# A change to a kernel

A Trainium2 kernel in Tile. Each change is traced through the code before it is run; then its result is given, and at the end why.

## The inputs

From the reference program:

~~~python
D_MODEL = 1024
BATCH = 1
SEQ = 512
DEPTH = 1
GRID_W = 64
N_META = 16
NA_HEADS = 8
NA_HEAD_DIM = 64
NA_WIN_ROWS = 8
NA_WIN_COLS = 16
DIFF_HEADS = 4
DIFF_HEAD_DIM = 64
NA_WIDTH = NA_HEADS * NA_HEAD_DIM
DIFF_WIDTH = DIFF_HEADS * 2 * DIFF_HEAD_DIM
N_BRANCH = 2
IN_SPLITS = (NA_WIDTH, NA_WIDTH, NA_WIDTH, DIFF_WIDTH, DIFF_WIDTH, DIFF_WIDTH, D_MODEL, D_MODEL)
IN_COLS = sum(IN_SPLITS)
D_FF = -(-(8 * D_MODEL) // (3 * 256)) * 256
Q_BLOCK = 128
ROPE_THETA = 10000.0
NORM_EPS = 1e-6
SUBLN_EPS = 1e-5
kernel_name = "hybrid_natten_diffattn_gated_block"
_drawn_inputs = setup_inputs
def setup_inputs(seed: int = 0) -> dict:
    key = jax.random.key(seed)
    ks = jax.random.split(key, 20)
    f32 = jnp.float32
    def nrm(k, shape, scale):
        return jax.random.normal(k, shape, f32) * scale
    return {
        "x": nrm(ks[0], (BATCH, SEQ, D_MODEL), 1.0),
        "meta_tokens": nrm(ks[1], (N_META, D_MODEL), 1.0),
        "mix_norm": 1.0 + nrm(ks[2], (DEPTH, D_MODEL), 0.02),
        "w_in": nrm(ks[3], (DEPTH, D_MODEL, IN_COLS), D_MODEL ** -0.5),
        "na_rpb": nrm(ks[4], (DEPTH, NA_HEADS, 2 * NA_WIN_ROWS - 1, 2 * NA_WIN_COLS - 1), 0.1),
        "lambda_q1": nrm(ks[5], (DEPTH, DIFF_HEAD_DIM), 0.1),
        "lambda_k1": nrm(ks[6], (DEPTH, DIFF_HEAD_DIM), 0.1),
        "lambda_q2": nrm(ks[7], (DEPTH, DIFF_HEAD_DIM), 0.1),
        "lambda_k2": nrm(ks[8], (DEPTH, DIFF_HEAD_DIM), 0.1),
        "diff_subln": 1.0 + nrm(ks[9], (DEPTH, 2 * DIFF_HEAD_DIM), 0.02),
        "w_na_out": nrm(ks[10], (DEPTH, NA_WIDTH, D_MODEL), NA_WIDTH ** -0.5),
        "w_diff_out": nrm(ks[11], (DEPTH, DIFF_WIDTH, D_MODEL), DIFF_WIDTH ** -0.5),
        "w_o": nrm(ks[12], (DEPTH, D_MODEL, D_MODEL), D_MODEL ** -0.5),
        "ffn_norm": 1.0 + nrm(ks[13], (DEPTH, D_MODEL), 0.02),
        "w_gate": nrm(ks[14], (DEPTH, D_MODEL, D_FF), D_MODEL ** -0.5),
        "w_up": nrm(ks[15], (DEPTH, D_MODEL, D_FF), D_MODEL ** -0.5),
        "w_down": nrm(ks[16], (DEPTH, D_FF, D_MODEL), D_FF ** -0.5),
        "final_norm": 1.0 + nrm(ks[17], (D_MODEL,), 0.02),
    }
def setup_inputs(seed=0):
    import zlib
    import numpy as np
    out = dict(_drawn_inputs(seed))
    spreads = {}
    factors = {'mix_norm': 3.299,
     'na_rpb': 8.0,
     'lambda_q1': 8.0,
     'lambda_k2': 3.286,
     'diff_subln': 5.661,
     'ffn_norm': 3.968,
     'final_norm': 2.868}
    for name, (base, spread) in spreads.items():
        noise = np.random.default_rng([zlib.crc32(name.encode()), seed]).standard_normal(out[name].shape)
        drawn = base * np.exp(spread * noise) if base else spread * noise
        out[name] = __import__('jax').numpy.asarray(drawn.astype(out[name].dtype))
    for name, factor in factors.items():
        out[name] = (out[name] * factor).astype(out[name].dtype)
    return out
~~~

## The kernel

This version passes the check below. Parts that the changes do not touch are left out, as marked.

~~~python
import math
from contextlib import ExitStack
import numpy as np
import concourse.bass as bass
import concourse.tile as tile
from concourse import mybir
from concourse.masks import make_identity
F32 = mybir.dt.float32
F32R = mybir.dt.float32r
I32 = mybir.dt.int32
AF = mybir.ActivationFunctionType
ALU = mybir.AluOpType
AX = mybir.AxisListType
PSUM = bass.MemoryType.PSUM
P = 128
D = 1024
KT = D // P
T = 512
NMETA = 16
LT = T + NMETA
HALF = LT // 2
GRID_W = 64
ROWS = T // GRID_W
NCH = 4
CB = GRID_W // NCH
D_FF = 2816
NF = D_FF // P
EPS = 1e-6
SUB_EPS = 1e-5
LAM_INIT = 0.8 - 0.6 * math.exp(-0.3 * 0)
KCOL = [0, 128, 272, 400]
MCOL = 256
NA_RANGE = [(0, 272), (0, 400), (128, 528), (256, 528)]
NA_CHUNKS = [[0, 1], [0, 1, 2], [1, 2, 3], [2, 3]]
BM_OFF = [0, 272, 672, 1072]
BM_W = 1344
NEG = -1.0e30
POOL_MOD, POOL_SET = 2, ()
FILL_A = 1.4
WARM = 3
FILL_B = 1.4
class Kernel:
    def __init__(self, tc, aps):
        self.tc = tc
        self.nc = tc.nc
        self.a = aps
        self.slot = 0
        self.pend = {}
        self.credit = 0.0
# ... lines 50 to 66 left out
        self.wemit = 0
# ... lines 68 to 70 left out
    def wload(self, i, parts=1):
        src, nk = self.pieces[i]
        raw = self.wp.tile([P, 8, P], F32, name="wraw", tag="wraw", bufs=3)
        self.wraw[i] = raw
        h = nk // parts
        return [lambda k=k: self.nc.sync.dma_start(raw[:, k:k + h], src[:, k:k + h])
                for k in range(0, nk, h)]
    def wsplit(self, i, parts=1, eng=None):
        nc = self.nc
        nk = self.pieces[i][1]
        raw = self.wraw.pop(i)
        hi = self.wp.tile([P, 8, P], F32R, name="whi", tag="whi", bufs=2)
        lo = self.wp.tile([P, 8, P], F32R, name="wlo", tag="wlo", bufs=2)
        if eng is None:
            eng = nc.gpsimd if 3 <= i < 40 and i % POOL_MOD in POOL_SET else nc.vector
        h = nk // parts
        for k in range(0, nk, h):
            nc.scalar.copy(hi[:, k:k + h], raw[:, k:k + h])
            eng.tensor_tensor(out=lo[:, k:k + h], in0=raw[:, k:k + h], in1=hi[:, k:k + h].bitcast(F32),
                              op=ALU.subtract)
        self.wt[i] = (hi, lo)
    def wnext(self):
        i = self.wtake
        for j in range(i, min(i + 4, len(self.pieces))):
            if j not in self.wt and j not in self.wraw and j >= self.wemit:
                for d in self.wload(j):
                    d()
                self.wemit = j + 1
        for j in range(i, min(i + 2, len(self.pieces))):
            if j in self.wraw:
                self.wsplit(j)
        self.wtake += 1
        return self.wt.pop(i)
    def mm3(self, outs, wh, wl, rhs, start, stop):
        nc = self.nc
        n = len(outs)
        for i in range(n):
            nc.tensor.matmul(outs[i], wh, rhs[i][0], start=start, stop=False)
        for i in range(n):
            nc.tensor.matmul(outs[i], wh, rhs[i][1], start=False, stop=False)
        for i in range(n):
            nc.tensor.matmul(outs[i], wl, rhs[i][0], start=False, stop=stop)
    def pj(self, name):
        return self.pjp.tile([P, T], F32, name=name, tag="pj")
    def split(self, hi, lo, src):
        self.nc.scalar.copy(hi, src)
        self.nc.vector.tensor_sub(lo, src, hi.bitcast(F32))
    def rsqrt(self, ms, eps, by=None):
        nc = self.nc
        p, n = ms.shape[0], ms.shape[1]
        m = self.sm.tile([P, 8], F32, name="rs_m", tag="rs_m", bufs=2)[:p, :n]
        t = self.sm.tile([P, 8], F32, name="rs_t", tag="rs_t", bufs=2)[:p, :n]
        y = self.sm.tile([P, 8], I32, name="rs_y", tag="rs_y", bufs=2)[:p, :n]
        if by is None:
            nc.vector.tensor_scalar(out=m, in0=ms, scalar1=eps, scalar2=None, op0=ALU.add)
        else:
            nc.vector.scalar_tensor_tensor(out=m, in0=by, scalar=eps, in1=ms, op0=ALU.mult, op1=ALU.add)
        nc.vector.tensor_scalar(out=y, in0=m.bitcast(I32), scalar1=1, scalar2=None,
                                op0=ALU.logical_shift_right)
        nc.vector.tensor_scalar(out=y, in0=y, scalar1=-1, scalar2=0x5F3759DF, op0=ALU.mult, op1=ALU.add)
        y = y.bitcast(F32)
        for _ in range(3):
            nc.vector.scalar_tensor_tensor(out=t, in0=y, scalar=-0.5, in1=y, op0=ALU.mult, op1=ALU.mult)
            nc.vector.tensor_tensor(out=t, in0=t, in1=m, op=ALU.mult)
            nc.vector.scalar_tensor_tensor(out=y, in0=t, scalar=1.5, in1=y, op0=ALU.add, op1=ALU.mult)
        return y
    def mean_sq(self, ps, sqs, w, n, ones):
        for c in range(n):
            for i, sq in enumerate(sqs):
                self.nc.tensor.matmul(ps[:w, c:c + 1], sq[:, c * w:(c + 1) * w], ones[:, 0:1],
                                      start=i == 0, stop=i == len(sqs) - 1)
    def diag(self, dst, y, w, n):
        self.nc.vector.tensor_tensor(out=dst, in0=self.ident[:w, :w].unsqueeze(1).to_broadcast([w, n, w]),
                                     in1=y.unsqueeze(2).to_broadcast([w, n, w]), op=ALU.mult)
    def fill(self, us):
        self.credit += us
        while self.credit > 0:
            c = next(self.stream, None)
            if c is None:
                self.credit = 0.0
                return
            self.credit -= c
    def drain_until(self, cond):
        while not cond():
            self.credit -= next(self.stream)
    def setup(self):
        nc, a = self.nc, self.a
        cp, at = self.cp, self.attn
# ... lines 159 to 162 left out
        vec = cp.tile([P, 25], F32, name="vec")
        nc.gpsimd.dma_start(vec, a["vec"])
        self.g1, self.g2, self.g3 = vec[:, 0:8], vec[:, 8:16], vec[:, 16:24]
        A1 = self.A1
        self.xh = A1.tile([P, KT, LT], F32R, name="xh")
        self.xl = A1.tile([P, KT, LT], F32R, name="xl")
        xr = []
        for tag in ("ath", "atl"):
            xb = at.tile([P, 4, LT], F32, name="xr", tag=tag, bufs=1)
            xr += [xb[:, i] for i in range(4)]
        w0 = self.wload(0, 2)
        self.wemit = 1
# ... lines 175 to 179 left out
        wz = at.tile([P, T], F32, name="wz", tag="o", bufs=2)
        nc.vector.memset(wz, 0.0)
        pz = self.pj("pz")
        for _ in range(WARM):
            nc.tensor.matmul(pz, wz[:, :P], wz, start=True, stop=True)
        self.wsplit(0, 2)
        for k in range(KT):
            nc.scalar.activation(self.xh[:, k], xr[k], AF.Copy, scale=self.g1[:, k:k + 1])
            nc.vector.scalar_tensor_tensor(out=self.xl[:, k], in0=xr[k],
                                           scalar=self.g1[:, k:k + 1], in1=self.xh[:, k].bitcast(F32),
                                           op0=ALU.mult, op1=ALU.subtract)
        sa = at.tile([P, LT], F32, name="sa", tag="w", bufs=2)
        ssq = at.tile([P, LT], F32, name="ssq", tag="w", bufs=2)
        nc.gpsimd.tensor_tensor(out=sa, in0=xr[0], in1=xr[0], op=ALU.mult)
        for k in (1, 2):
            sq = at.tile([P, LT], F32, name="sq", tag="e", bufs=3)
# ... lines 196 to 198 left out
        for k in (4, 5, 6, 7):
            sq = at.tile([P, LT], F32, name="sq", tag="e", bufs=3)
            nc.scalar.activation(sq, xr[k], AF.Square)
            nc.vector.tensor_tensor(out=ssq, in0=ssq, in1=sq, op=ALU.add)
        self.ssq = (sa, ssq)
        self.ones_d = cp.tile([P, 1], F32, name="ones_d")
        nc.gpsimd.memset(self.ones_d, 1.0 / D)
        self.ones_h = cp.tile([P, 1], F32, name="ones_h")
        nc.gpsimd.memset(self.ones_h, 1.0 / P)
        self.ones = cp.tile([P, P], F32, name="ones")
        nc.gpsimd.memset(self.ones, 1.0)
        self.ident = cp.tile([P, P], F32, name="ident")
        make_identity(nc, self.ident)
        self.cos = self.attn.tile([P, LT], F32, name="cos")
        self.sin = self.attn.tile([P, LT], F32, name="sin")
        nc.gpsimd.dma_start(self.cos, a["rope"][0])
        nc.gpsimd.dma_start(self.sin, a["rope"][1])
        lv = self.sm.tile([P, 4, 64], F32, name="lv")
        nc.gpsimd.dma_start(lv, a["lam"].partition_broadcast(P))
        self.mask = at.tile([P, 3, 48], F32, name="mask")
        nc.gpsimd.dma_start(self.mask, a["mask"])
        self.aM = [at.tile([P, T], F32R, name=f"aM{i}") for i in range(2)]
        self.VM = [at.tile([P, 2, P], F32R, name=f"VM{i}") for i in range(2)]
        for t in self.aM + self.VM:
            nc.gpsimd.memset(t.bitcast(F32), 0.0)
        self.gs = cp.tile([P, 1], F32, name="gs")
        nc.gpsimd.tensor_scalar(out=self.gs, in0=vec[:, 24:25], scalar1=1.0 - LAM_INIT,
                                scalar2=None, op0=ALU.mult)
        self.lv = lv
        self.R = A1.tile([P, LT], F32, name="R")
        self.na = 0
        self.nv = 0
    def stats(self, later):
        nc = self.nc
        W = 88
        ms = self.pj("ms")
        self.mean_sq(ms, self.ssq, W, 6, self.ones_d)
        y = self.rsqrt(ms[:W, 0:6], EPS)
        yield 1.3
        dg = self.attn.tile([P, LT], F32, name="dg", tag="e", bufs=3)
        self.diag(dg[:W].rearrange("p (c q) -> p c q", c=6), y, W, 6)
        yield 2.0
        for i in range(2):
            s = slice(i * HALF, (i + 1) * HALF)
            rp = self.pj("rp")
            nc.tensor.matmul(rp[:, :HALF], self.ones[:W], dg[:W, s], start=True, stop=True)
            nc.scalar.copy(self.R[:, s], rp[:, :HALF])
            nc.vector.tensor_tensor(out=self.cos[:, s], in0=self.cos[:, s], in1=self.R[:, s], op=ALU.mult)
            nc.vector.tensor_tensor(out=self.sin[:, s], in0=self.sin[:, s], in1=self.R[:, s], op=ALU.mult)
        for fn in later:
            fn()
        lt = self.sm.tile([P, 2, 64], F32, name="lt")
        le = self.sm.tile([P, 2], F32, name="le")
        self.nlam = self.cp.tile([P, 1], F32, name="nlam")
        for i in range(2):
            nc.vector.tensor_tensor_reduce(out=lt[:, i], in0=self.lv[:, 2 * i], in1=self.lv[:, 2 * i + 1],
                                           scale=1.0, scalar=0.0, op0=ALU.mult, op1=ALU.add,
                                           accum_out=le[:, i:i + 1])
        nc.scalar.activation(le, le, AF.Exp)
        nc.vector.tensor_tensor(out=self.nlam, in0=le[:, 1:2], in1=le[:, 0:1], op=ALU.subtract)
        nc.vector.tensor_scalar(out=self.nlam, in0=self.nlam, scalar1=-LAM_INIT, scalar2=None, op0=ALU.add)
        yield 1.0
    def dense_full(self, name, outs):
        wh, wl = self.wnext()
        ps = [self.pj(name + "0"), self.pj(name + "1")]
        outs += [p[:, :HALF] for p in ps]
        for k in range(KT):
            self.mm3(outs, wh[:, k], wl[:, k],
                     [(self.xh[:, k, i * HALF:(i + 1) * HALF], self.xl[:, k, i * HALF:(i + 1) * HALF])
                      for i in range(2)], k == 0, k == KT - 1)
            if k < KT - 1:
                yield 0.7
    def dense_real(self, name, outs):
        wh, wl = self.wnext()
        ps = self.pj(name)
        outs.append(ps)
        o = v2(ps)
        for k in range(KT):
            self.mm3([o], wh[:, k], wl[:, k], [(rcols(self.xh[:, k]), rcols(self.xl[:, k]))],
                     k == 0, k == KT - 1)
            if k < KT - 1:
                yield 0.65
    def gate_block(self, dst, between=None):
        o = []
        n = 0
        for c in self.dense_real("pg", o):
            yield c
            n += 1
            if n == 4 and between is not None:
                yield from between
        self.nc.vector.tensor_tensor(out=v2(dst), in0=v2(o[0]), in1=rcols(self.R), op=ALU.mult)
        yield 0.65
    def stack_q(self, qhl, st):
        nc = self.nc
        for c in range(2):
            r = slice(64 * c, 64 * c + 64)
            qs = self.attn.tile([P, T], F32R, name="qs", tag="qs", bufs=3)
            nc.sync.dma_start(qs.bitcast(F32)[0:64], qhl.bitcast(F32)[r, 0])
            nc.sync.dma_start(qs.bitcast(F32)[64:128], qhl.bitcast(F32)[r, 1])
            st["q"].append(qs)
    def stack_k(self, khl, st):
        nc = self.nc
        for c in range(2):
            r = slice(64 * c, 64 * c + 64)
            kd = self.attn.tile([P, 2, LT], F32R, name="kd", tag="kd", bufs=3)
            nc.sync.dma_start(kd.bitcast(F32)[0:64], khl.bitcast(F32)[r])
            nc.sync.dma_start(kd.bitcast(F32)[64:128], khl.bitcast(F32)[r])
            st["k"].append(kd)
    def v_dense(self, st):
        nc = self.nc
        outs = []
        yield from self.dense_full("pv", outs)
        vt = self.stg.tile([P, LT], F32, name="vt", tag="vt", bufs=1)
        for i in range(2):
            s = slice(i * HALF, (i + 1) * HALF)
            nc.vector.tensor_tensor(out=vt[:, s], in0=outs[i], in1=self.R[:, s], op=ALU.mult)
        st["vt"] = vt
        yield 0.7
    def v_transpose(self, st, diff):
        nc = self.nc
        vt = st["vt"]
        tp = self.tp.tile([P, T], F32, name="tpv", tag="tp")
        for c in range(NCH):
            nc.tensor.transpose(tp[:, c * P:(c + 1) * P], vt[:, KCOL[c]:KCOL[c] + P], self.ident)
        vhl = self.attn.tile([P, 8, P], F32R, name="vhl", tag="vhl", bufs=2)
        vm = self.VM[self.nv % 2]
        self.nv += 1
        if diff:
            vh, vl = vhl[:, 0:4], vhl[:, 4:8]
            tv = tp.rearrange("p (c e) -> p c e", c=4)
            self.split(vh, vl, tv)
        else:
            tv = tp.rearrange("p (c e) -> p c e", c=8)
            self.split(vhl[:, :, 0:64], vhl[:, :, 64:128], tv)
        yield 0.45
        mp = self.tp.tile([P, T], F32, name="mpv", tag="tp")
        nc.tensor.transpose(mp[0:NMETA, :P], vt[:, MCOL:MCOL + NMETA], self.ident)
        if diff:
            nc.scalar.copy(vm[0:16, 0], mp[0:16, :P])
            nc.vector.tensor_sub(vm[64:80, 0], mp[0:16, :P], vm[0:16, 0].bitcast(F32))
            nc.scalar.copy(vm[32:48, 0], vm[0:16, 0].bitcast(F32))
        else:
            mv = mp[0:16, :P].rearrange("p (h e) -> p h e", h=2)
            nc.scalar.copy(vm[0:16, :, 0:64], mv)
            nc.vector.tensor_sub(vm[0:16, :, 64:128], mv, vm[0:16, :, 0:64].bitcast(F32))
            nc.scalar.copy(vm[32:48], vm[0:16].bitcast(F32))
        st["v"] = vhl
        st["vm"] = vm
        yield 0.1
    def rope(self, raw, hl, cos, sin, n):
        nc = self.nc
        sw = self.attn.tile([P, LT], F32, name="sw", tag="sw", bufs=2)
        for i in range(4):
            j = i ^ 1
            nc.sync.dma_start(sw[32 * i:32 * i + 32, :n], raw[32 * j:32 * j + 32, :n])
        shp = (lambda t: v2(t)) if n == T else (lambda t: t)
        nc.vector.tensor_tensor(out=shp(raw[:, :n]), in0=shp(raw[:, :n]), in1=cos, op=ALU.mult)
        nc.vector.tensor_tensor(out=shp(sw[:, :n]), in0=shp(sw[:, :n]), in1=sin, op=ALU.mult)
        nc.vector.tensor_tensor(out=raw[:, :n], in0=raw[:, :n], in1=sw[:, :n], op=ALU.add)
        self.split(hl[:, 0], hl[:, 1], raw[:, :n])
    def k_dense(self, u, st, diff, defer=None):
        nc = self.nc
        outs = []
        yield from self.dense_full("pk", outs)
        khl = self.stg.tile([P, 2, LT], F32R, name="khl", tag="khl", bufs=1)
        raw = self.stg.tile([P, LT], F32, name="raw", tag="raw", bufs=2)
        for i in range(2):
            s = slice(i * HALF, (i + 1) * HALF)
            if diff:
                nc.scalar.copy(raw[:, s], outs[i])
            else:
                nc.vector.tensor_tensor(out=raw[:, s], in0=outs[i], in1=self.R[:, s], op=ALU.mult)
        def rest():
            if diff:
                self.rope(raw, khl, self.cos, self.sin, LT)
            else:
                self.split(khl[:, 0], khl[:, 1], raw)
            self.stack_k(khl, st)
        if defer is None:
            rest()
        else:
            defer.append(rest)
        yield 0.7
    def q_dense(self, u, st, diff, defer=None):
        nc = self.nc
        outs = []
        yield from self.dense_real("pq", outs)
        ps = outs[0]
        qhl = self.stg.tile([P, 2, T], F32R, name="qhl", tag="qhl", bufs=1)
        raw = self.stg.tile([P, LT], F32, name="raw", tag="raw", bufs=2)[:, :T]
        if diff:
            nc.scalar.activation(raw, ps, AF.Copy, scale=0.125)
        else:
            nc.vector.scalar_tensor_tensor(out=v2(raw), in0=v2(ps), scalar=0.125, in1=rcols(self.R),
                                           op0=ALU.mult, op1=ALU.mult)
        def rest():
            if diff:
                self.rope(raw, qhl, rcols(self.cos), rcols(self.sin), T)
            else:
                self.split(qhl[:, 0], qhl[:, 1], raw)
            self.stack_q(qhl, st)
            st["ready"] = True
        if defer is None:
            rest()
        else:
            defer.append(rest)
        yield 0.65
    def at_tiles(self, st):
        st["ath"] = self.attn.tile([P, NCH, T], F32R, name="ath", tag="ath", bufs=1)
        st["atl"] = self.attn.tile([P, NCH, T], F32R, name="atl", tag="atl", bufs=1)
        st["mp"] = self.mp.tile([P, T], F32, name="mp", tag="mp")
    def meta_evac(self, mp, third):
        nc = self.nc
        am = self.aM[self.na % 2]
        self.na += 1
        nc.scalar.copy(am[0:16], mp[0:16])
        nc.vector.tensor_sub(am[32:48], mp[0:16], am[0:16].bitcast(F32))
        if third:
            nc.scalar.copy(am[64:80], am[0:16].bitcast(F32))
        return am
    def d_scores(self, h, st, s):
        nc, at = self.nc, self.attn
        b, c = s // 2, s % 2
        q = slice(b * P, (b + 1) * P)
        if s == 0:
            st["l1"] = self.sm.tile([P, 4], F32, name="l1", tag="l1", bufs=2)
        if c == 0:
            st["l"] = self.sm.tile([P, 2], F32, name="l", tag="l", bufs=4)
            st["e"] = []
        l = st["l"]
        sc = self.sp.tile([P, 2, 512], F32, name="s", tag="s")
# ... lines 430 to 434 left out
        m = self.sm.tile([P, 1], F32, name="m", tag="m", bufs=4)
        nc.vector.tensor_reduce(out=m, in_=sc[:, :, :HALF], op=ALU.max, axis=AX.XY, negate=True)
        e = at.tile([P, LT], F32, name="e", tag="e", bufs=3)
# ... lines 438 to 440 left out
        if c == 1:
            r = self.sm.tile([P, 1], F32, name="r", tag="r", bufs=4)
# ... lines 443 to 446 left out
            w = at.tile([P, LT], F32, name="w", tag="w", bufs=2)
            nc.vector.scalar_tensor_tensor(out=w, in0=e, scalar=r, in1=st["e"][0], op0=ALU.mult, op1=ALU.add)
            self.at_slot(2, lambda: self.d_transpose(h, st, b, w))
    def d_transpose(self, h, st, b, w):
# ... lines 451 to 455 left out
        tp = self.tp.tile([P, T], F32, name="tp", tag="tp")
# ... lines 457 to 463 left out
    def d_pv(self, h, st, am):
# ... lines 465 to 471 left out
        o = self.attn.tile([P, T], F32, name="o", tag="o", bufs=2)
        nc.scalar.copy(o, pv)
        sq = self.attn.tile([P, LT], F32, name="sqh", tag="e", bufs=3)
        nc.scalar.activation(sq[:, :T], o, AF.Square)
        self.at_slot(1, lambda: self.d_norm1(h, st, o, sq))
    def d_norm1(self, h, st, o, sq):
        ms = self.pj("msh")
        self.mean_sq(ms, [sq[:, :T]], P, 4, self.ones_h)
        y = self.rsqrt(ms[:, 0:4], SUB_EPS, st["l1"])
        dg = self.attn.tile([P, LT], F32, name="dg", tag="e", bufs=3)
        self.diag(dg[:, :T].rearrange("p (c q) -> p c q", c=4), y, P, 4)
        self.at_slot(1, lambda: self.d_norm2(h, o, dg))
    def d_norm2(self, h, o, dg):
        nc = self.nc
        rp = self.pj("rph")
        nc.tensor.matmul(rp, self.ones, dg[:, :T], start=True, stop=True)
        nc.vector.scalar_tensor_tensor(out=self.od[:, h], in0=o, scalar=self.gs[:, 0:1], in1=rp,
                                       op0=ALU.mult, op1=ALU.mult)
    def build_bm(self, head):
        nc, a = self.nc, self.a
        tt = self.attn.tile([P, ROWS, 48], F32, name="toep", tag="toep", bufs=1)
        nc.gpsimd.dma_start(tt, a["rpb"][head])
        bm = self.attn.tile([P, BM_W], F32, name="bm", tag="bm", bufs=2)
# ... lines 495 to 507 left out
    def n_scores(self, u, st, s):
        nc, at = self.nc, self.attn
# ... lines 510 to 514 left out
        if b % 2 == 0:
            st["sc"] = self.sp.tile([P, 2, 512], F32, name="s", tag="s")
# ... lines 517 to 519 left out
        e = at.tile([P, LT], F32, name="en", tag="e", bufs=3)
        m = self.sm.tile([P, 1], F32, name="m", tag="m", bufs=4)
        l = self.sm.tile([P, 2], F32, name="l", tag="l", bufs=4)
# ... lines 523 to 527 left out
        w = at.tile([P, LT], F32, name="w", tag="w", bufs=2)
        nc.vector.tensor_scalar(out=w[:, :n], in0=e[:, :n], scalar1=l[:, 1:2], scalar2=None, op0=ALU.mult)
        self.at_slot(2, lambda: self.n_transpose(u, st, hd, b, w))
    def n_transpose(self, u, st, hd, b, w):
# ... lines 532 to 536 left out
        tp = self.tp.tile([P, T], F32, name="tp", tag="tp")
# ... lines 538 to 548 left out
    def n_pv(self, u, st, hd, am, ath, atl):
# ... lines 550 to 558 left out
        if hd == 0:
            st["on"] = self.attn.tile([P, T], F32, name="on", tag="o", bufs=2)
        on = st["on"]
        r = slice(64 * hd, 64 * hd + 64)
        tmp = self.attn.tile([P, LT], F32, name="otmp", tag="e", bufs=3)
        nc.scalar.copy(tmp[r, :T], pv[64:128])
        nc.vector.tensor_tensor(out=on[r], in0=pv[0:64], in1=tmp[r, :T], op=ALU.add)
        if hd == 1:
            self.split(self.onh[:, u], self.onl[:, u], on)
            if u == 3:
                st["done"] = True
    def at_slot(self, d, fn):
        self.pend.setdefault(self.slot + d, []).append(fn)
    def dense_unit(self, i):
        diff = i % 2 == 0
        u = i // 2
        st = self.sts[i]
        st.update(q=[], k=[])
        yield from self.k_dense(u, st, diff)
        yield from self.q_dense(u, st, diff)
        yield from self.v_dense(st)
        yield from self.gate_block(self.gates[:, i], self.v_transpose(st, diff))
    def dense_first(self):
        st = self.sts[0]
        st.update(q=[], k=[])
        later = []
        yield from self.k_dense(0, st, True, later)
        yield from self.q_dense(0, st, True, later)
        g = self.stats(later)
        for n, c in enumerate(self.v_dense(st)):
            if n in (2, 5):
                next(g)
            if n == 6:
                next(g)
        yield from self.gate_block(self.gates[:, 0], self.v_transpose(st, True))
    def stream_a(self):
        for i in range(1, 8):
            while self.cur < i - 1:
                yield None
            yield from self.dense_unit(i)
        while self.cur < 7:
            yield None
        self.sstg.close()
        X2 = self.sM2.enter_context(self.tc.tile_pool(name="M2", bufs=1, side="right"))
        self.m2 = X2.tile([P, KT, T], F32, name="m2")
        for m in range(8):
            yield from self.gate_block(self.m2[:, m])
        yield from self.diff_out()
    def diff_out(self):
# ... lines 608 to 610 left out
        odh = self.attn.tile([P, NCH, T], F32R, name="odh", tag="ath", bufs=1)
        odl = self.attn.tile([P, NCH, T], F32R, name="odl", tag="atl", bufs=1)
# ... lines 613 to 625 left out
    def run(self):
        tc, nc, a = self.tc, self.nc, self.a
        es = ExitStack()
        self.cp = es.enter_context(tc.tile_pool(name="cp", bufs=1))
        self.sm = es.enter_context(tc.tile_pool(name="sm", bufs=1))
        self.wp = es.enter_context(tc.tile_pool(name="wp", bufs=1))
        sA2 = ExitStack()
        A2 = sA2.enter_context(tc.tile_pool(name="A2", bufs=1))
        self.od = A2.tile([P, 4, T], F32, name="od")
        self.onh = A2.tile([P, 4, T], F32R, name="onh")
        self.onl = A2.tile([P, 4, T], F32R, name="onl")
        self.gates = A2.tile([P, 8, T], F32, name="gates")
        sA1 = ExitStack()
        self.A1 = sA1.enter_context(tc.tile_pool(name="A1", bufs=1))
        sat = ExitStack()
        self.attn = sat.enter_context(tc.tile_pool(name="attn", bufs=1))
        self.sstg = ExitStack()
        self.stg = self.sstg.enter_context(tc.tile_pool(name="stg", bufs=1, side="right"))
        self.sM2 = ExitStack()
        sps = ExitStack()
        self.pjp = sps.enter_context(tc.tile_pool(name="pjp", bufs=3, space=PSUM))
        self.tp = sps.enter_context(tc.tile_pool(name="tp", bufs=2, space=PSUM))
        self.mp = sps.enter_context(tc.tile_pool(name="mp", bufs=1, space=PSUM))
        self.sp = sps.enter_context(tc.tile_pool(name="sp", bufs=1, space=PSUM))
# ... lines 650 to 654 left out
        for _ in self.dense_first():
# ... lines 656 to 679 left out
        for _ in self.stream:
# ... lines 681 to 687 left out
    def phase_b(self, sA2):
        tc, nc, a = self.tc, self.nc, self.a
        with ExitStack() as top:
            self.pjp = top.enter_context(tc.tile_pool(name="pjb", bufs=8, space=PSUM))
            X = top.enter_context(tc.tile_pool(name="X", bufs=1, side="right"))
            x1 = X.tile([P, KT, T], F32, name="x1")
            bt = top.enter_context(tc.tile_pool(name="bt", bufs=1, side="right"))
            sX = ExitStack()
            XG = sX.enter_context(tc.tile_pool(name="XG", bufs=1, side="right"))
            xgh = XG.tile([P, KT, T], F32R, name="xgh")
            xgl = XG.tile([P, KT, T], F32R, name="xgl")
# ... lines 699 to 701 left out
            M = sM.enter_context(tc.tile_pool(name="M", bufs=1))
            mh = M.tile([P, KT, T], F32R, name="mh")
            ml = M.tile([P, KT, T], F32R, name="ml")
# ... lines 705 to 719 left out
            ssq = bt.tile([P, T], F32, name="ssq2", tag="ssq", bufs=1)
            for m in range(KT):
# ... lines 722 to 725 left out
                nc.vector.tensor_tensor(out=x1[:, m], in0=x1[:, m], in1=po, op=ALU.add)
                nc.scalar.activation(xgh[:, m], x1[:, m], AF.Copy, scale=self.g2[:, m:m + 1])
                nc.vector.scalar_tensor_tensor(out=xgl[:, m], in0=x1[:, m], scalar=self.g2[:, m:m + 1],
                                               in1=xgh[:, m].bitcast(F32), op0=ALU.mult, op1=ALU.subtract)
                sq = self.sum_sq(bt, ssq, x1[:, m], m)
            sM.close()
            sA2.close()
            sG = ExitStack()
            G = sG.enter_context(tc.tile_pool(name="G", bufs=1))
            gh = G.tile([P, NF, T], F32R, name="gh")
            gl = G.tile([P, NF, T], F32R, name="gl")
            R2 = bt.tile([P, T], F32, name="R2")
            for f in range(NF):
                pgu = []
                for j in range(2):
                    wh, wl = self.wnext()
                    ps = self.pj("pf")
                    for k in range(KT):
                        self.mm3([ps], wh[:, k], wl[:, k], [(xgh[:, k], xgl[:, k])], k == 0, k == KT - 1)
                    pgu.append(ps)
                    if f == 0 and j == 0:
                        ms = self.pj("ms2")
                        self.mean_sq(ms, (ssq, sq), P, 4, self.ones_d)
                        y = self.rsqrt(ms[:, 0:4], EPS)
                        dg = bt.tile([P, T], F32, name="dg", tag="t0", bufs=3)
                        self.diag(dg.rearrange("p (c q) -> p c q", c=4), y, P, 4)
                if f == 0:
                    rp = self.pj("rp2")
                    nc.tensor.matmul(rp, self.ones, dg, start=True, stop=True)
                    nc.scalar.copy(R2, rp)
                s = bt.tile([P, T], F32, name="s", tag="t0", bufs=3)
                u = bt.tile([P, T], F32, name="u", tag="t1", bufs=2)
                nc.vector.tensor_tensor(out=s, in0=pgu[0], in1=R2, op=ALU.mult)
                nc.scalar.activation(s, s, AF.Silu)
                nc.vector.tensor_tensor(out=u, in0=pgu[1], in1=R2, op=ALU.mult)
                nc.vector.tensor_tensor(out=u, in0=s, in1=u, op=ALU.mult)
                self.split(gh[:, f], gl[:, f], u)
            sX.close()
            W2 = top.enter_context(tc.tile_pool(name="W2", bufs=1, side="right"))
            ssq = bt.tile([P, T], F32, name="ssq3", tag="ssq", bufs=1)
            for m in range(KT - 1):
                pd = self.pj("pdn")
                for k in range(NF):
                    if k % 8 == 0:
                        wh, wl = self.wnext()
                    self.mm3([pd], wh[:, k % 8], wl[:, k % 8], [(gh[:, k], gl[:, k])], k == 0, k == NF - 1)
                nc.vector.tensor_tensor(out=x1[:, m], in0=x1[:, m], in1=pd, op=ALU.add)
                self.sum_sq(bt, ssq, x1[:, m], m)
                nc.scalar.activation(x1[:, m], x1[:, m], AF.Copy, scale=self.g3[:, m:m + 1])
            wq = []
            for p in range(3):
                raw = W2.tile([P, 8, P], F32, name=f"raw{p}")
                hi = W2.tile([P, 8, P], F32R, name=f"hi{p}")
                lo = W2.tile([P, 8, P], F32R, name=f"lo{p}")
# ... lines 780 to 784 left out
            H = T // 2
            def dense(t):
                pd = self.pj("pdh")[:, :H]
                for k in range(NF):
                    wh, wl = wq[k // 8]
                    self.mm3([pd], wh[:, k % 8], wl[:, k % 8], [(gh[:, k, t], gl[:, k, t])], k == 0, k == NF - 1)
                    yield k
                nc.vector.tensor_tensor(out=x1[:, m, t], in0=x1[:, m, t], in1=pd, op=ALU.add)
            def finish(t):
                sq = bt.tile([P, T], F32, name="sq", tag="t0", bufs=3)[:, :H]
                nc.scalar.activation(sq, x1[:, m, t], AF.Square)
                nc.scalar.activation(x1[:, m, t], x1[:, m, t], AF.Copy, scale=self.g3[:, m:m + 1])
                ms = self.pj("ms3")
                self.mean_sq(ms, (sq,), P, 2, self.ones_d)
                v = self.sm.tile([P, 2], F32, name="v3", tag="v3", bufs=2)
                y = self.sm.tile([P, 2], F32, name="y3", tag="y3", bufs=2)
                u = self.sm.tile([P, 2], F32, name="u3", tag="u3", bufs=2)
                c0 = t.start // P
                nc.vector.tensor_tensor(out=v, in0=ms[:, 0:2], in1=msa[:, c0:c0 + 2], op=ALU.add)
                nc.scalar.activation(u, v, AF.Sqrt)
                nc.vector.reciprocal(y, u)
                nc.vector.scalar_tensor_tensor(out=u, in0=y, scalar=-0.5, in1=y, op0=ALU.mult, op1=ALU.mult)
                nc.vector.tensor_tensor(out=u, in0=u, in1=v, op=ALU.mult)
                nc.vector.scalar_tensor_tensor(out=y, in0=u, scalar=1.5, in1=y, op0=ALU.add, op1=ALU.mult)
                yield
                dg = bt.tile([P, T], F32, name="dg", tag="t1", bufs=2)[:, :H]
                self.diag(dg.rearrange("p (c q) -> p c q", c=2), y, P, 2)
                rp = self.pj("rp3")[:, :H]
                nc.tensor.matmul(rp, self.ones, dg, start=True, stop=True)
                rs = bt.tile([P, T], F32, name="rs", tag="t0", bufs=3)[:, :H]
                nc.scalar.copy(rs, rp)
                for c in (0, 3, 1, 2):
                    o = x1[:, 2 * c:2 * c + 2, t]
                    eng, r = (nc.gpsimd, rs) if c == 3 else (nc.vector, rp)
                    eng.tensor_tensor(out=o, in0=o, in1=r.unsqueeze(1).to_broadcast([P, 2, H]), op=ALU.mult)
                    (nc.sync, nc.scalar)[c % 2].dma_start(
                        a["out"][2 * c:2 * c + 2, :, t].rearrange("m p t -> p m t"), o)
                yield
            for k in dense(slice(0, H)):
                if k == 3:
                    ms = self.pj("msa")
                    self.mean_sq(ms, (ssq,), P, 4, self.ones_d)
                    msa = self.sm.tile([P, 4], F32, name="msa")
                    nc.vector.tensor_scalar(out=msa, in0=ms[:, 0:4], scalar1=EPS, scalar2=None, op0=ALU.add)
            fin = finish(slice(0, H))
            for k in dense(slice(H, T)):
                if k in (4, 10):
                    next(fin)
            for _ in finish(slice(H, T)):
                pass
            sG.close()
    def sum_sq(self, bt, ssq, x, m):
        nc = self.nc
        if m == 0:
            nc.scalar.activation(ssq, x, AF.Square)
            return None
        sq = bt.tile([P, T], F32, name="sq", tag="t0", bufs=3)
        nc.scalar.activation(sq, x, AF.Square)
        if m < KT - 1:
            nc.gpsimd.tensor_tensor(out=ssq, in0=ssq, in1=sq, op=ALU.add)
        return sq
def v2(t):
    return t.rearrange("p (b n) -> p b n", b=2)
def rcols(t):
    return bass.AP(t.tensor, t.offset, [list(t.ap[0]), [272, 2], [1, 256]])
_INS = ["x", "vec", "lam", "w_in", "rope", "mask", "rpb", "w_df", "w_na", "w_o", "w_gate", "w_up", "w_down"]
def _blocks(w, nb):
    k = w.shape[0] // P
    return np.ascontiguousarray(w.reshape(k, P, nb, P).transpose(2, 1, 0, 3))
def _perm():
    j, r, c = np.meshgrid(np.arange(NCH), np.arange(ROWS), np.arange(CB), indexing="ij")
    return (r * GRID_W + j * CB + c).reshape(-1)
# ... lines 857 to 874 left out
    rope = np.stack([np.cos(ang)[i], np.sin(ang)[i] * sgn]).astype(np.float32)
# ... lines 876 to 879 left out
        st = np.clip(c - 8, 0, GRID_W - 16)
# ... lines 881 to 897 left out
def kernel(**inputs):
# ... lines 899 to 903 left out
    for name in _INS:
        t = arr[name]
        arrays[f"in_{name}_dram"] = t
        aps[name] = nc.dram_tensor(f"in_{name}_dram", t.shape, mybir.dt.from_np(t.dtype),
                                   kind="ExternalInput").ap()
    aps["out"] = nc.dram_tensor("out_0_dram", (KT, P, T), F32, kind="ExternalOutput").ap()
# ... lines 910 to 917 left out
~~~

## The check

Each version is built for the chip and then run in the instruction-level simulator with its race detector on. The run must end, and the outputs must be finite and agree with the reference within bounds. A version can fail by a data race, a semaphore race, a deadlock, NaN or inf, wrong values, a read of memory that it has not written, or a refusal by the build. The simulator fills memory that was never written with NaN and refuses most reads of bytes that still belong to an earlier tile. Tile gives a tile its slot at its first write; tiles of one tag take their slots in the order in which the code first writes them, while other ready work may be reordered; a deadlock over slots is found when the kernel is built. The race detector takes semaphore waits and drains, with what follows from them, as order. Queue order serves between TensorE's matmuls and transposes, except in the row-tile case below; on another engine it does not order a compute instruction's write after an earlier compute instruction's read, whatever the distance. It also counts as data races, when nothing orders them, two engines on one PSUM bank and 32-partition quadrant, reads included; two matmuls from different row tiles of one tiling mode into one bank and quadrant; and two Pool instructions in which different Q7 cores both read or both write the same 16 partitions, the cores being counted from each operand's start partition. A wait on an engine's compute instruction covers its earlier compute instructions. Most reads of SBUF or PSUM bytes last written under another tensor's name are refused, padding included.

## Change 1, to the kernel above

~~~diff
--- before.py
+++ after.py
@@ -38,6 +38,7 @@
 POOL_MOD, POOL_SET = 2, ()
 FILL_A = 1.4
 WARM = 3
+ST_N = (10, 11, 12, 13, 16, 17)
 FILL_B = 1.4
 class Kernel:
     def __init__(self, tc, aps):
@@ -134,11 +135,11 @@
             nc.vector.tensor_tensor(out=t, in0=t, in1=m, op=ALU.mult)
             nc.vector.scalar_tensor_tensor(out=y, in0=t, scalar=1.5, in1=y, op0=ALU.add, op1=ALU.mult)
         return y
-    def mean_sq(self, ps, sqs, w, n, ones):
+    def mean_sq(self, ps, sq, w, n, ones):
         for c in range(n):
-            for i, sq in enumerate(sqs):
-                self.nc.tensor.matmul(ps[:w, c:c + 1], sq[:, c * w:(c + 1) * w], ones[:, 0:1],
-                                      start=i == 0, stop=i == len(sqs) - 1)
+            self.nc.tensor.matmul(ps[:w, c:c + 1], sq[:, c * w:(c + 1) * w], ones[:, 0:1],
+                                  start=True, stop=True)
+            yield
     def diag(self, dst, y, w, n):
         self.nc.vector.tensor_tensor(out=dst, in0=self.ident[:w, :w].unsqueeze(1).to_broadcast([w, n, w]),
                                      in1=y.unsqueeze(2).to_broadcast([w, n, w]), op=ALU.mult)
@@ -183,11 +184,20 @@
         for _ in range(WARM):
             nc.tensor.matmul(pz, wz[:, :P], wz, start=True, stop=True)
         self.wsplit(0, 2)
+        for d in self.wload(1):
+            d()
+        self.wemit = 2
+        self.cos = at.tile([P, LT], F32, name="cos")
+        self.sin = at.tile([P, LT], F32, name="sin")
         for k in range(KT):
             nc.scalar.activation(self.xh[:, k], xr[k], AF.Copy, scale=self.g1[:, k:k + 1])
-            nc.vector.scalar_tensor_tensor(out=self.xl[:, k], in0=xr[k],
-                                           scalar=self.g1[:, k:k + 1], in1=self.xh[:, k].bitcast(F32),
-                                           op0=ALU.mult, op1=ALU.subtract)
+            x = nc.vector.scalar_tensor_tensor(out=self.xl[:, k], in0=xr[k],
+                                               scalar=self.g1[:, k:k + 1], in1=self.xh[:, k].bitcast(F32),
+                                               op0=ALU.mult, op1=ALU.subtract)
+        self.last_x = getattr(x, "ins", x)
+        self.wsplit(1)
+        nc.sync.dma_start(self.cos, a["rope"][0])
+        nc.sync.dma_start(self.sin, a["rope"][1])
         sa = at.tile([P, LT], F32, name="sa", tag="w", bufs=2)
         ssq = at.tile([P, LT], F32, name="ssq", tag="w", bufs=2)
         nc.gpsimd.tensor_tensor(out=sa, in0=xr[0], in1=xr[0], op=ALU.mult)
@@ -200,7 +210,8 @@
             sq = at.tile([P, LT], F32, name="sq", tag="e", bufs=3)
             nc.scalar.activation(sq, xr[k], AF.Square)
             nc.vector.tensor_tensor(out=ssq, in0=ssq, in1=sq, op=ALU.add)
-        self.ssq = (sa, ssq)
+        nc.vector.tensor_tensor(out=ssq, in0=ssq, in1=sa, op=ALU.add)
+        self.ssq = ssq
         self.ones_d = cp.tile([P, 1], F32, name="ones_d")
         nc.gpsimd.memset(self.ones_d, 1.0 / D)
         self.ones_h = cp.tile([P, 1], F32, name="ones_h")
@@ -209,10 +220,6 @@
         nc.gpsimd.memset(self.ones, 1.0)
         self.ident = cp.tile([P, P], F32, name="ident")
         make_identity(nc, self.ident)
-        self.cos = self.attn.tile([P, LT], F32, name="cos")
-        self.sin = self.attn.tile([P, LT], F32, name="sin")
-        nc.gpsimd.dma_start(self.cos, a["rope"][0])
-        nc.gpsimd.dma_start(self.sin, a["rope"][1])
         lv = self.sm.tile([P, 4, 64], F32, name="lv")
         nc.gpsimd.dma_start(lv, a["lam"].partition_broadcast(P))
         self.mask = at.tile([P, 3, 48], F32, name="mask")
@@ -232,7 +239,9 @@
         nc = self.nc
         W = 88
         ms = self.pj("ms")
-        self.mean_sq(ms, self.ssq, W, 6, self.ones_d)
+        for c, _ in enumerate(self.mean_sq(ms, self.ssq, W, 6, self.ones_d)):
+            if c % 2 == 1:
+                yield 0.7
         y = self.rsqrt(ms[:W, 0:6], EPS)
         yield 1.3
         dg = self.attn.tile([P, LT], F32, name="dg", tag="e", bufs=3)
@@ -250,10 +259,11 @@
         lt = self.sm.tile([P, 2, 64], F32, name="lt")
         le = self.sm.tile([P, 2], F32, name="le")
         self.nlam = self.cp.tile([P, 1], F32, name="nlam")
-        for i in range(2):
-            nc.vector.tensor_tensor_reduce(out=lt[:, i], in0=self.lv[:, 2 * i], in1=self.lv[:, 2 * i + 1],
-                                           scale=1.0, scalar=0.0, op0=ALU.mult, op1=ALU.add,
-                                           accum_out=le[:, i:i + 1])
+        with self.tc.issue_after(self.last_x):
+            for i in range(2):
+                nc.vector.tensor_tensor_reduce(out=lt[:, i], in0=self.lv[:, 2 * i], in1=self.lv[:, 2 * i + 1],
+                                               scale=1.0, scalar=0.0, op0=ALU.mult, op1=ALU.add,
+                                               accum_out=le[:, i:i + 1])
         nc.scalar.activation(le, le, AF.Exp)
         nc.vector.tensor_tensor(out=self.nlam, in0=le[:, 1:2], in1=le[:, 0:1], op=ALU.subtract)
         nc.vector.tensor_scalar(out=self.nlam, in0=self.nlam, scalar1=-LAM_INIT, scalar2=None, op0=ALU.add)
@@ -476,11 +486,13 @@
         self.at_slot(1, lambda: self.d_norm1(h, st, o, sq))
     def d_norm1(self, h, st, o, sq):
         ms = self.pj("msh")
-        self.mean_sq(ms, [sq[:, :T]], P, 4, self.ones_h)
+        for _ in self.mean_sq(ms, sq, P, 4, self.ones_h):
+            self.fill(0.6)
+            self.credit -= 0.6
         y = self.rsqrt(ms[:, 0:4], SUB_EPS, st["l1"])
         dg = self.attn.tile([P, LT], F32, name="dg", tag="e", bufs=3)
         self.diag(dg[:, :T].rearrange("p (c q) -> p c q", c=4), y, P, 4)
-        self.at_slot(1, lambda: self.d_norm2(h, o, dg))
+        self.at_slot(2, lambda: self.d_norm2(h, o, dg))
     def d_norm2(self, h, o, dg):
         nc = self.nc
         rp = self.pj("rph")
@@ -582,15 +594,23 @@
         st = self.sts[0]
         st.update(q=[], k=[])
         later = []
-        yield from self.k_dense(0, st, True, later)
-        yield from self.q_dense(0, st, True, later)
+        for _ in self.k_dense(0, st, True, later):
+            pass
+        for _ in self.q_dense(0, st, True, later):
+            pass
         g = self.stats(later)
-        for n, c in enumerate(self.v_dense(st)):
-            if n in (2, 5):
+        n = 8
+        for c in self.v_dense(st):
+            if n in ST_N:
                 next(g)
-            if n == 6:
+            n += 1
+        gb = self.gate_block(self.gates[:, 0], self.v_transpose(st, True))
+        for c in gb:
+            if n in ST_N:
                 next(g)
-        yield from self.gate_block(self.gates[:, 0], self.v_transpose(st, True))
+            n += 1
+        assert next(g, None) is None
+        yield 0.0
     def stream_a(self):
         for i in range(1, 8):
             while self.cur < i - 1:
@@ -727,7 +747,7 @@
                 nc.scalar.activation(xgh[:, m], x1[:, m], AF.Copy, scale=self.g2[:, m:m + 1])
                 nc.vector.scalar_tensor_tensor(out=xgl[:, m], in0=x1[:, m], scalar=self.g2[:, m:m + 1],
                                                in1=xgh[:, m].bitcast(F32), op0=ALU.mult, op1=ALU.subtract)
-                sq = self.sum_sq(bt, ssq, x1[:, m], m)
+                self.sum_sq(bt, ssq, x1[:, m], m, KT)
             sM.close()
             sA2.close()
             sG = ExitStack()
@@ -735,6 +755,7 @@
             gh = G.tile([P, NF, T], F32R, name="gh")
             gl = G.tile([P, NF, T], F32R, name="gl")
             R2 = bt.tile([P, T], F32, name="R2")
+            held = []
             for f in range(NF):
                 pgu = []
                 for j in range(2):
@@ -742,24 +763,25 @@
                     ps = self.pj("pf")
                     for k in range(KT):
                         self.mm3([ps], wh[:, k], wl[:, k], [(xgh[:, k], xgl[:, k])], k == 0, k == KT - 1)
+                        if f == 0 and j == 1 and k < 4:
+                            if k == 0:
+                                ms = self.pj("ms2")
+                                msg = self.mean_sq(ms, ssq, P, 4, self.ones_d)
+                            next(msg)
                     pgu.append(ps)
-                    if f == 0 and j == 0:
-                        ms = self.pj("ms2")
-                        self.mean_sq(ms, (ssq, sq), P, 4, self.ones_d)
-                        y = self.rsqrt(ms[:, 0:4], EPS)
-                        dg = bt.tile([P, T], F32, name="dg", tag="t0", bufs=3)
-                        self.diag(dg.rearrange("p (c q) -> p c q", c=4), y, P, 4)
                 if f == 0:
+                    y = self.rsqrt(ms[:, 0:4], EPS)
+                    dg = bt.tile([P, T], F32, name="dg", tag="t0", bufs=3)
+                    self.diag(dg.rearrange("p (c q) -> p c q", c=4), y, P, 4)
+                held.append((f, pgu))
+                if f == 0:
+                    continue
+                if f == 1:
                     rp = self.pj("rp2")
                     nc.tensor.matmul(rp, self.ones, dg, start=True, stop=True)
                     nc.scalar.copy(R2, rp)
-                s = bt.tile([P, T], F32, name="s", tag="t0", bufs=3)
-                u = bt.tile([P, T], F32, name="u", tag="t1", bufs=2)
-                nc.vector.tensor_tensor(out=s, in0=pgu[0], in1=R2, op=ALU.mult)
-                nc.scalar.activation(s, s, AF.Silu)
-                nc.vector.tensor_tensor(out=u, in0=pgu[1], in1=R2, op=ALU.mult)
-                nc.vector.tensor_tensor(out=u, in0=s, in1=u, op=ALU.mult)
-                self.split(gh[:, f], gl[:, f], u)
+                while held:
+                    self.glu(bt, R2, gh, gl, *held.pop(0))
             sX.close()
             W2 = top.enter_context(tc.tile_pool(name="W2", bufs=1, side="right"))
             ssq = bt.tile([P, T], F32, name="ssq3", tag="ssq", bufs=1)
@@ -770,7 +792,7 @@
                         wh, wl = self.wnext()
                     self.mm3([pd], wh[:, k % 8], wl[:, k % 8], [(gh[:, k], gl[:, k])], k == 0, k == NF - 1)
                 nc.vector.tensor_tensor(out=x1[:, m], in0=x1[:, m], in1=pd, op=ALU.add)
-                self.sum_sq(bt, ssq, x1[:, m], m)
+                self.sum_sq(bt, ssq, x1[:, m], m, KT - 1)
                 nc.scalar.activation(x1[:, m], x1[:, m], AF.Copy, scale=self.g3[:, m:m + 1])
             wq = []
             for p in range(3):
@@ -795,7 +817,8 @@
                 nc.scalar.activation(sq, x1[:, m, t], AF.Square)
                 nc.scalar.activation(x1[:, m, t], x1[:, m, t], AF.Copy, scale=self.g3[:, m:m + 1])
                 ms = self.pj("ms3")
-                self.mean_sq(ms, (sq,), P, 2, self.ones_d)
+                for _ in self.mean_sq(ms, sq, P, 2, self.ones_d):
+                    yield
                 v = self.sm.tile([P, 2], F32, name="v3", tag="v3", bufs=2)
                 y = self.sm.tile([P, 2], F32, name="y3", tag="y3", bufs=2)
                 u = self.sm.tile([P, 2], F32, name="u3", tag="u3", bufs=2)
@@ -811,38 +834,45 @@
                 self.diag(dg.rearrange("p (c q) -> p c q", c=2), y, P, 2)
                 rp = self.pj("rp3")[:, :H]
                 nc.tensor.matmul(rp, self.ones, dg, start=True, stop=True)
-                rs = bt.tile([P, T], F32, name="rs", tag="t0", bufs=3)[:, :H]
-                nc.scalar.copy(rs, rp)
-                for c in (0, 3, 1, 2):
-                    o = x1[:, 2 * c:2 * c + 2, t]
-                    eng, r = (nc.gpsimd, rs) if c == 3 else (nc.vector, rp)
-                    eng.tensor_tensor(out=o, in0=o, in1=r.unsqueeze(1).to_broadcast([P, 2, H]), op=ALU.mult)
-                    (nc.sync, nc.scalar)[c % 2].dma_start(
-                        a["out"][2 * c:2 * c + 2, :, t].rearrange("m p t -> p m t"), o)
+                for i, (c, n) in enumerate(((0, 1), (1, 1), (2, 2), (4, 2), (6, 2))):
+                    o = x1[:, c:c + n, t]
+                    nc.vector.tensor_tensor(out=o, in0=o, in1=rp.unsqueeze(1).to_broadcast([P, n, H]), op=ALU.mult)
+                    (nc.sync, nc.scalar)[i % 2].dma_start(
+                        a["out"][c:c + n, :, t].rearrange("m p t -> p m t"), o)
                 yield
             for k in dense(slice(0, H)):
                 if k == 3:
                     ms = self.pj("msa")
-                    self.mean_sq(ms, (ssq,), P, 4, self.ones_d)
+                    msg = self.mean_sq(ms, ssq, P, 4, self.ones_d)
+                if 3 <= k < 7:
+                    next(msg)
+                if k == 7:
                     msa = self.sm.tile([P, 4], F32, name="msa")
                     nc.vector.tensor_scalar(out=msa, in0=ms[:, 0:4], scalar1=EPS, scalar2=None, op0=ALU.add)
             fin = finish(slice(0, H))
             for k in dense(slice(H, T)):
-                if k in (4, 10):
+                if k in (4, 5, 6, 13):
                     next(fin)
             for _ in finish(slice(H, T)):
                 pass
             sG.close()
-    def sum_sq(self, bt, ssq, x, m):
+    def glu(self, bt, R2, gh, gl, f, pgu):
+        nc = self.nc
+        s = bt.tile([P, T], F32, name="s", tag="t0", bufs=3)
+        u = bt.tile([P, T], F32, name="u", tag="t1", bufs=2)
+        nc.vector.tensor_tensor(out=s, in0=pgu[0], in1=R2, op=ALU.mult)
+        nc.scalar.activation(s, s, AF.Silu)
+        nc.vector.tensor_tensor(out=u, in0=pgu[1], in1=R2, op=ALU.mult)
+        nc.vector.tensor_tensor(out=u, in0=s, in1=u, op=ALU.mult)
+        self.split(gh[:, f], gl[:, f], u)
+    def sum_sq(self, bt, ssq, x, m, n):
         nc = self.nc
         if m == 0:
             nc.scalar.activation(ssq, x, AF.Square)
-            return None
-        sq = bt.tile([P, T], F32, name="sq", tag="t0", bufs=3)
-        nc.scalar.activation(sq, x, AF.Square)
-        if m < KT - 1:
-            nc.gpsimd.tensor_tensor(out=ssq, in0=ssq, in1=sq, op=ALU.add)
-        return sq
+        else:
+            sq = bt.tile([P, T], F32, name="sq", tag="t0", bufs=3)
+            nc.scalar.activation(sq, x, AF.Square)
+            (nc.gpsimd if m < n - 1 else nc.vector).tensor_tensor(out=ssq, in0=ssq, in1=sq, op=ALU.add)
 def v2(t):
     return t.rearrange("p (b n) -> p b n", b=2)
 def rcols(t):
~~~

### Trace

1. The diff, in order.
 - `ST_N` is new and holds six step indices.
 - `mean_sq` becomes a generator over one `sq`, with one start/stop matmul per column.
 - `setup` loads and splits weight piece 1 (tags wraw, whi, wlo). It moves cos/sin earlier and to the sync queue, saves `last_x`, and adds `sa` into `ssq`.
 - `stats` yields three times within `mean_sq`, and the lambda reductions sit under `issue_after`.
 - `d_norm1` interleaves `fill`, and `d_norm2` moves from slot +1 to +2 (`dg`, tag e, bufs 3).
 - `dense_first` steps `g` by `ST_N` across `v_dense` and `gate_block` (pj banks, `R`, `vt`).
 - Phase B: `held` and `glu` delay f=0; `ms2`, `msa` and `ms3` are spread out; the output is cut 1,1,2,2,2; `sum_sq` takes `n` and picks gpsimd or vector.

2. `mean_sq`. For c=0..5 with w=88, columns `c*88:(c+1)*88` end at 528 = LT. Each matmul writes `ps[:88, c:c+1]` with `start=True`. That clears the written-bits of the ms bank, but no column is accumulated later and data is not cleared, so columns 0..c-1 survive. The interleaved dense matmuls write other pj banks. Does any caller forget to drive it? `stats` enumerates it, `d_norm1` and `finish` loop over it, and `ms2` and `msa` call `next` four times for n=4. Four nexts emit c=0,1,2,3, since each matmul comes before its yield. No column is missing.

3. `setup` weights. `wload(0, 2)` and `wsplit(0, 2)` come first, then `wload(1)`, `wemit = 2`, `wsplit(1)`. wraw has 3 slots and two are used; whi/wlo have 2 slots, for pieces 0 and 1. At the first `wnext`, i=0: j=0,1 are in `wt`; j=2,3 satisfy `j >= self.wemit` and are loaded. `for j in range(i, min(i + 2, ...))` finds neither 0 nor 1 in `wraw`, so nothing splits and piece 0 pops. At the second, i=1, piece 4 loads and piece 2 splits into piece 0's slot, whose readers are the k_dense matmuls already emitted. No cycle arises.

4. cos/sin. Both tiles are created before `nc.sync.dma_start(self.cos, a["rope"][0])`, and the later creation is deleted. Their first reader is the R multiply in `stats`, after the DMA in program order. The final `ssq + sa` reads `sa`, which the Pool multiply writes and Tile orders. This hunk leaves every byte written before use.

5. `issue_after(self.last_x)`. `last_x` is the k=7 Vector instruction, and the block traces Vector reductions only, all later in the code. The edge points backwards, to a write into `xl`, which has had its slot since k=0, so here it closes no cycle.

6. How many resumptions does `stats` need? `mean_sq` gives c=0..5, with yields at c=1,3,5, so resumptions 1, 2 and 3 end there. Resumption 4 runs `rsqrt` and stops at `yield 1.3`. Resumption 5 runs `diag` and stops at `yield 2.0`. Resumption 6 runs the `rp` loop, which contains `nc.scalar.copy(self.R[:, s], rp[:, :HALF])`, the cos/sin products, `later` and lambda, then `yield 1.0`. The seventh call returns None, so the assert holds. `ST_N` has six entries, so the count matches.

7. Where do the six fall? `n = 8` at the start of `v_dense`. `dense_full` has `if k < KT - 1: yield 0.7` with KT=8, so it yields after k=0..6. Those seven yields carry n=8,9,10,11,12,13,14. `next(g)` runs at 10, 11, 12 and 13, which are resumptions 1..4; the last ends after `rsqrt`. At n=14 nothing runs.

8. Resuming after n=14 runs k=7's `mm3` and leaves `dense_full`. `v_dense` then continues at once: `nc.vector.tensor_tensor(out=vt[:, s], in0=outs[i], in1=self.R[:, s], op=ALU.mult)` for i=0,1, then `yield 0.7`, which is n=15 and not in `ST_N`. So `vt` reads R[:, 0:264] and R[:, 264:528] with `g` standing at `yield 1.3`.

9. Who has written R by then? `self.R = A1.tile([P, LT], F32, name="R")` in `setup` only names the tile. The only printed write is the copy in resumption 6. `gate_block` starts at n=16: its first yield runs resumption 5 (diag), and its second, n=17, runs resumption 6. R's first write is therefore emitted after the two Vector reads.

10. Could tracking turn the order round? Tile derives dependencies from accesses in traced order. A read followed by a write becomes write-after-read, which keeps the R copy behind the `vt` multiply. No edge makes the read wait for the later copy. In the old code `next(g)` at n=2, 5 and 6 finished the R copies before `v_dense` reached its multiply; that order is gone. The q and k work does not touch R here, because diff is True and both evacuate by ScalarE, while the rope work is deferred through `later`. Nothing printed fills R earlier. Some lines of `run` and `setup` are left out (650 to 654 among them), and the diff shows no addition of such a write.

11. Does pj block first? pv0 and pv1 hold two of three banks and ms the third. ms is released by the first `rsqrt` op in resumption 4. pv0/pv1 are released by the `vt` multiplies, which precede pg and rp in the code. Slot supply alone gives no circular wait. The trouble is that R has no slot and no content when it is read.

12. Remaining places. `d_norm1` holds msh beside the stream's one open bank (pq, or pg for h=3), two banks in all; its evacuation needs no further pj bank once R exists. Holding `dg` one slot longer occupies one of 3 e-slots. Part of that path is left out, and the printed lines show no certain cycle.

13. Phase B. Up to f=1 the pool holds two pf, ms2, two more pf and rp2: six of eight. `glu` for f=0 follows the R2 copy, so the same pattern is done in the right order there. `finish` yields after c=0, c=1, the Newton step and the output, and the nexts at k=4, 5, 6 and 13 match those four. `msa` is formed at k=7 of the first half, before `finish` reads it. Output groups (0,1), (1,1), (2,2), (4,2), (6,2) cover eight blocks.

14. Weighing. The R read in step 8 is certain on every schedule and lies in the first dense pass. Its consequence, NaN in `vt`, would be downstream of the uninitialised read itself. The other suspicions are at most possible and come later. The expected result is that the run is refused at, or fails on, the read of never-written R, whether that shows at the missing slot or at the bytes.

Verdict before the run: it reads memory that it has not written, or goes out of bounds (chance of passing: 3 in 100).

### Result

The version read memory that it had not written, or went out of bounds.

~~~text
RuntimeError: Attempt to read data for sbuf tensor R_195 (id: 43) accessed memory that's uninitialized
~~~

## Trying a fix

Steps 8 and 9 found this: R_195 in the message is the tile `R`, read by the `vt` multiplies after n=14, while resumption 6, its first writer, runs at n=17. The repair has to place all six `ST_N` entries between 8 and 14.

~~~diff
--- before.py
+++ after.py
@@ -39,5 +39,5 @@
 FILL_A = 1.4
 WARM = 3
-ST_N = (10, 11, 12, 13, 16, 17)
+ST_N = (8, 9, 10, 11, 13, 14)
 FILL_B = 1.4
 class Kernel:
~~~

Resumption 6 now runs at n=14, so both halves of `R` are written before `vt` reads them, and the six resumptions still satisfy the assert. With pv0 and pv1 open, ms and then the two rp tiles take turns in the third pj bank, and each is released by reads emitted before the next write. The remaining risk is a fault in the interleaved `d_norm1` or the later `d_norm2` that the first one hid; the printed lines show none for certain. Chance of passing: 86 in 100.

The patched version passed the check.

The run confirms that the new `ST_N` lets this version pass; it was not run on a chip. The patch cures the fault, since the R copies now precede the `vt` multiplies. It gives up the spread of `stats` into `gate_block`, whose `if n in ST_N` is now never true. "has to place all six" is too strong: another starting `n` with the entries moved along with it, or two resumptions at one step, would also do, as long as all six come before the `vt` multiplies. Changing the starting `n` alone would not do: entry 10 needs a start of at most 10, and entry 17 needs one of at least 11.

## Why change 1 failed

The deciding rule, that a read must follow a write of its bytes, comes from the check and the message; that the write comes too late comes from the code. Before the change, `next(g)` at n=6 protected these lines. The message names no instruction, but the patch points to the reader: it moves the R copies from n=17 to n=14, and the `vt` multiplies are the only reads of R in the code that runs between those two places. A chip would be harmed too: by the code, `vt` would be multiplied by whatever SBUF held, giving wrong V for the first unit (not run).

The trace in hindsight. Steps 6 to 9 decided it, and the recount agrees. Step 11's "R has no slot" is not what the run reports: the message reads a placed tensor and finds only its content missing. That also settles step 14's "missing slot or at the bytes" as the bytes. Step 10's doubt about left-out lines of `run` and `setup` is settled as well: none of them had written all the bytes of R that were read. Step 12 rested partly on left-out lines. Its `dg` held one slot longer and its `msh` beside the stream's open bank stand unchanged in the patched version, so neither was a fault for the check.

To carry over. When a generator's steps are rescheduled across other generators, number every resumption and find the one that first writes each shared tile. Then confirm that every byte is written before the first code that reads it, which may be code after the consumer's last inner yield, because a matching total of resumptions does not show this.
